# A change to a kernel

A Trainium2 kernel in raw Bass. Each change is traced through the code before it is run; then its result is given, and at the end why.

## The inputs

From the reference program:

~~~python
D_MODEL = 1024
BATCH = 1
SEQ = 128
DEPTH = 2
DEC_BATCH = 1
DEC_SEQ = 512
PAST_LEN = 128
GRID_W = 64
N_BRANCH = 4
BR_W = 512
H_A = 4
DK_A = 128
DV_A = 128
CHUNK = 64
CONV_K = 3
HY_BANDS = 16
HY_EMB = 1 + 2 * HY_BANDS
HY_FF = 64
H_C = 4
DH_C = 128
WIN_R = 8
WIN_C = 16
H_D = 4
DQK_D = 64
DV_D = 128
Q_BLOCK = 128
ROPE_BASE = 10000.0
EPS = 1e-6
N_A = 4 * BR_W + 4 * H_A
N_B = 4 * BR_W
N_C = 4 * BR_W
N_D = 4 * BR_W
N_IN = N_A + N_B + N_C + N_D
kernel_name = 'hybrid_prefix_diffusion_trunk_step'
~~~

The reference program's inputs, by name, type and shape:

~~~text
x_prompt: float32 [1, 128, 1024]
x_sample: float32 [1, 512, 1024]
state_gdn: float32 [1, 2, 2, 4, 128, 128]
cache_nat_kv: float32 [1, 2, 2, 4, 128, 128]
cache_diff_kv: float32 [1, 2, 2, 4, 128, 128]
c: float32 [1, 1024]
c_ctx: float32 [1024]
w_mod: float32 [2, 1024, 3072]
b_mod: float32 [2, 3072]
g_pre: float32 [2, 1024]
g_post: float32 [2, 1024]
w_in: float32 [2, 1024, 8208]
gdn_conv: float32 [2, 3, 1536]
gdn_a_log: float32 [2, 2, 4]
gdn_dt_bias: float32 [2, 2, 4]
gdn_norm: float32 [2, 128]
hy_conv: float32 [2, 3, 1536]
hy_w1: float32 [2, 33, 64]
hy_b1: float32 [2, 64]
hy_w2: float32 [2, 64, 64]
hy_b2: float32 [2, 64]
hy_w3: float32 [2, 64, 1024]
hy_b3: float32 [2, 1024]
hy_decay: float32 [2, 1024]
hy_skip: float32 [2, 2, 512]
nat_rpb: float32 [2, 4, 15, 31]
diff_lam: float32 [2, 4, 64]
diff_norm: float32 [2, 128]
w_branch: float32 [2, 4, 512, 1024]
w_merge: float32 [2, 1024, 4096]
b_merge: float32 [2, 4096]
w_out: float32 [2, 1024, 1024]
~~~

## The kernel

This version passes the check below. Parts that the changes do not touch are left out, as marked.

~~~python
import concourse.bass as bass
from concourse import mybir
from contextlib import ExitStack
import math
import numpy as np
DEPTH, D, NT, SAMPLE, PROMPT = 2, 1024, 640, 512, 128
HALF = NT // 2
TILES, KT, HEADS, W = 5, 8, 4, 128
GRID_W, WIN_R, WIN_C = 64, 8, 16
BANDS, HY_EMB, HY_FF = 16, 33, 64
EPS = 1e-6
LEVELS = 7
FRONT = 10
# ... lines 14 to 28 left out
def program(nc, I, O):
# ... lines 30 to 32 left out
    with ctx:
        def sb(name, shape, dt=f32):
            return ctx.enter_context(nc.sbuf_tensor(name, [shape[0], int(np.prod(shape[1:]))], dt))
# ... lines 36 to 41 left out
        h_hi, h_lo = (sb(n, [128, KT, NT], f32r) for n in ("h_hi", "h_lo"))
        h_hi_v, h_lo_v = view(h_hi, KT, NT), view(h_lo, KT, NT)
        raw_t = sb("raw", [128, MOD_RING, KT, 128])
        raw = view(raw_t, MOD_RING, KT, 128)
        w_hi_t, w_lo_t = (sb(n, [128, SPLITS, KT, 128], f32r) for n in ("w_hi", "w_lo"))
        w_hi, w_lo = view(w_hi_t, SPLITS, KT, 128), view(w_lo_t, SPLITS, KT, 128)
        y_hi_t, y_lo_t = (sb(n, [128, HEADS, NT], f32r) for n in ("y_hi", "y_lo"))
        y_hi, y_lo = view(y_hi_t, HEADS, NT), view(y_lo_t, HEADS, NT)
        merged_t = sb("merged", [128, KT, NT])
        merged = view(merged_t, KT, NT)
        tmp640 = sb("tmp640", [128, NT])
        ident, ones = sb("ident", [128, 128]), sb("ones", [128, 128])
        tri_t, strict_t = sb("tri", [128, 2, 128]), sb("strict", [128, 2, 128])
        tri, strict = view(tri_t, 2, 128), view(strict_t, 2, 128)
        level_t = sb("level", [128, 128], u8)
        level = view(level_t, 2, 64)
        blocks_t = sb("blocks", [128, 36])
        lower_16, own_16 = blocks_t[:, 0:32], blocks_t[:, 32:36]
        ident_64 = sb("ident_64", [128, 64])
        dist, w_dist = sb("dist", [128, TILES]), sb("w_dist", [128, 3])
        neg_half = sb("neg_half", [128, 16])
        tri_mid_t = sb("tri_mid", [128, 2, 128])
        tri_mid = view(tri_mid_t, 2, 128)
        fold_16 = sb("fold_16", [32, 16])
        small_t = sb("small", [128, DEPTH * HEADS, NSMALL])
        small = view(small_t, DEPTH * HEADS, NSMALL)
        vecs_t = sb("vecs", [128, DEPTH, NVEC])
        vecs = view(vecs_t, DEPTH, NVEC)
        cond_raw, cond_t = sb("cond_raw", [128, KT * 2]), sb("cond", [128, KT, 32])
        cond = view(cond_t, KT, 32)
        mods_t = sb("mod", [128, DEPTH, 24, 2])
        mods = view(mods_t, DEPTH, 24, 2)
        mod_rows_t = sb("mod_rows", [128, 2, 128])
        mod_rows = view(mod_rows_t, 2, 128)
        g_scale_t = sb("g_scale", [128, KT, 2])
        g_scale = view(g_scale_t, KT, 2)
        lam_in = sb("lam_in", [128, 256])
        lam_s = sb("lam_s", [128, 8])
        ab_w = sb("ab_w", [128, KT, 16])
        ab_both_t = sb("ab_both", [128, KT, 32], f32r)
        ab_both = view(ab_both_t, KT, 32)
        ab_s = sb("ab_s", [128, 10, 40])
        hid_t = sb("hid", [65, NT])
        hy_w12 = sb("hy_w12", [HY_FF, 2 * HY_FF])
        hid_tmp_t = sb("hid_tmp", [HY_FF, 2, NT])
        gate_sg_t = sb("gate_sg", [128, 2, NT])
        gate_sg = view(gate_sg_t, 2, NT)
# ... lines 89 to 95 stand in the diff
            def __init__(self, at=0):
                self.at = at
            def take(self, *dims):
                n = int(np.prod(dims))
# ... lines 100 to 104 left out
        M = ctx.enter_context(nc.psum_tensor("mix", [128, 2048], f32))
# ... lines 106 to 113 left out
            def at(self, layer, n):
                return layer * (self.per * self.step) + n * self.step + self.first
        def held(eng):
            eng.sem_inc(passed[eng.engine.name], 1)
# ... lines 118 to 155 left out
        A_fmm, A_fev = per_unit("A_front_mm", FRONT), per_unit("A_front_out", FRONT)
        A_rn = per_unit("A_rn")
        A_oss, A_orn = per_unit("A_oss"), per_unit("A_orn")
        A_dm, A_rest = per_unit("A_masked", 2), per_unit("A_rest")
        A_own, A_lat = per_unit("A_own_blocks", 3), per_unit("A_lat")
        A_relay = per_unit("A_relay", 6, step=16)
        A_relay_pool = per_unit("A_relay_pool", 4, step=16)
        A_q, A_qn, A_d, A_x = per_unit("A_q", 4), per_unit("A_qn", 6), per_unit("A_d", 4), per_unit("A_x", 5)
# ... lines 164 to 207 left out
        A_tmv = a.take(2 * TILES, 128)
        gate_alt = view(area, 2, NT, at=a.at - 2 * NT)
        D32, X16 = a.take(2, TILES, 32), a.take(TILES, 4, 16)
        kq = a.take(3, SP1)
        tile = lambda t: slice(CONV_TILE[t], CONV_TILE[t] + 128)
        dec = a.take(2, TILES, 128)
        decTs = [a.take(2, TILES, 128) for _ in range(2)]
# ... lines 215 to 217 left out
        XT = a.take(2, TILES, 128)
# ... lines 219 to 223 left out
        Rk, Rv, kd = (view(merged_t, 2, TILES, 128, at=i * 2 * NT) for i in range(3))
        o_tm = view(merged_t, TILES, 128, at=6 * NT)
        gram = view(gate_sg_t, TILES, 2, 128)
# ... lines 227 to 235 left out
        SP_TILES = 3
        def blocks_in(eng, t, sig):
            eng.dma_start(Z_t[8 * t:8 * t + 8, :], C16[:, t, :]).then_inc(sig.sem, sig.step)
# ... lines 239 to 243 left out
        QUARTERS = tuple((slice(32 * i, 32 * i + 32), slice(32 * (i % 2), 32 * (i % 2) + 32)) for i in range(4))
        JOIN_ORDER = (0, 1, 3, 4, 2, 6, 7, 5, 9, 8, 10, 11)
        JOIN_BRANCH = (20, 23, 25, 27)
# ... lines 247 to 253 stand in the diff
        Fi_t, Fi_p = [b_.take(2, 2, 129) for _ in range(2)], b_.take(2, 128)
        hid_eo = b_.take(4, 128)
        B_c = b_.take(3, SP1)
# ... lines 257 to 274 left out
        bias = c_.take(4, SAMPLE)
# ... lines 276 to 293 left out
        def banks(p, at=0):
# ... lines 295 to 325 left out
        def begin(eng, i):
# ... lines 327 to 329 left out
            eng.drain().then_inc(started, 1)
# ... lines 331 to 335 left out
        def _(sp):
# ... lines 337 to 345 left out
            for layer in range(DEPTH):
# ... lines 347 to 374 left out
                def relay(h):
                    sp.wait_ge(A_own.sem, A_own.at(layer, 3 * h + 2))
# ... lines 377 to 379 left out
                    sp.wait_ge(A_own.sem, A_own.at(layer, 3 * h + 3))
# ... lines 381 to 423 left out
        def _(pool):
            P = nc.gpsimd
            P.memset(neg_half[:, :], -0.5)
            held(pool)
            P.drain()
# ... lines 429 to 431 left out
            def power(layer, start_sig, n_wait, done_sig, cols, at=0):
                pool.wait_ge(start_sig.sem, start_sig.at(layer, n_wait))
                held(pool)
                P.tensor_tensor(stat[:, at:at + cols], stat[:, at:at + cols], neg_half[:, 0:cols], ALU.pow).then_inc(done_sig.sem, done_sig.step)
            def load_small(layer):
                pool.dma_start(hy_w12[0:HY_FF, :], I["w12"][layer, :, :]).then_inc(layer_in2[2].sem, layer_in2[2].step)
                pool.dma_start(feat[:, :], I["feat"]).then_inc(layer_in2[3].sem, layer_in2[3].step)
                pool.dma_start(lam_in[:, :], I["lam"][layer, :, :].to_broadcast([128, 256])).then_inc(layer_in2[0].sem, layer_in2[0].step)
                pool.dma_start(ab_w[:, :], I["ab_w"][layer, :, :]).then_inc(layer_in2[1].sem, layer_in2[1].step)
            for layer in range(DEPTH):
                if layer == 0:
                    power(layer, x_sq, 1, x_rn, 5)
                    for dst, src in ((dist, I["dist"]), (tri_t, I["tri"]), (ones, I["ones"]), (strict_t, I["strict"]), (small_t, I["small"])):
# ... lines 445 to 454 left out
                P.memset(pads, 0.0).then_inc(pad_zero.sem, pad_zero.step)
# ... lines 456 to 469 left out
                def pt(out, a_, b_):
                    return P.tensor_tensor(out, a_, b_, ALU.mult)
                def A_both(v):
                    return v.unsqueeze(1).to_broadcast([128, 2, TILES, 128])
                def A_mask(mask):
                    return mask.unsqueeze(2).to_broadcast([128, 2, TILES, 128])
                def A_head(i, h):
# ... lines 477 to 510 stand in the diff
                    pool.wait_ge(A_oss.sem, A_oss.at(layer, h + 1))
                    held(pool)
                    P.tensor_tensor(root, root, neg_half[:, 0:5], ALU.pow)
                    held(pool)
                    P.drain()
                    pt(root, root, rn_q(h)).then_inc(A_orn.sem, A_orn.step)
# ... lines 517 to 520 left out
                def A_store_done(h):
                    pool.wait_ge(A_s_out.sem, A_s_out.at(layer, h + 1))
                    held(pool)
                    P.drain().then_inc(A_stored.sem, A_stored.step)
# ... lines 525 to 527 left out
                for h in range(HEADS):
# ... lines 529 to 533 left out
                    pool.wait_ge(A_own.sem, A_own.at(layer, 3 * h + 3))
                    held(pool)
                    P.drain()
                    for t in range(SP_TILES, TILES):
# ... lines 538 to 543 stand in the diff
                    P.memset(o_tm, 0.0).then_inc(A_rest.sem, A_rest.step)
                    if h:
                        A_store_done(h - 1)
                    if h < HEADS - 1:
# ... lines 548 to 568 left out
                pool.dma_start(dec_abs, I["decay"][layer, :, :].rearrange("o (a b) -> o a b", a=4).to_broadcast([128, 4, 256])).then_inc(layer_in2[4].sem, layer_in2[4].step)
# ... lines 570 to 577 left out
                with pool.Fori(0, HEADS) as h:
                    pool.wait_ge(C["mx"].sem, C["mx"].at(layer, h * 5))
                    held(pool)
                    for r in range(SAMPLE // GRID_W):
                        e = int(r > 0)
                        at = GRID_W * (WIN_R - 2 + e - r)
                        src = I["bias"][layer, h, 64 * e:64 * e + 64, at:at + SAMPLE]
                        pool.dma_start(bias[16 * r:16 * r + 16, :, :], src.rearrange("(b i) c -> i b c", b=4)).then_inc(C["bias"].sem, C["bias"].step)
# ... lines 586 to 595 left out
                    P.drain().then_inc(C["stored"].sem, C["stored"].step)
# ... lines 597 to 618 left out
                for h in range(HEADS):
# ... lines 620 to 628 left out
                    P.drain().then_inc(Dd["stored"].sem, Dd["stored"].step)
# ... lines 630 to 654 left out
        def _(pe):
# ... lines 656 to 685 left out
            for layer in range(DEPTH):
# ... lines 687 to 820 left out
                def A_front(h, u):
# ... lines 822 to 825 left out
                    if FRONT * h + u >= 2:
                        pe.wait_ge(A_fev.sem, A_fev.at(layer, FRONT * h + u - 1))
# ... lines 828 to 849 left out
                def A_level_q(h):
                    pe.wait_ge(A_su.sem, A_su.at(layer, 5 * h))
                    if h < HEADS - 1:
                        pe.wait_ge(A_fev.sem, A_fev.at(layer, FRONT * (h + 1) + 3))
                    for d in range(2):
                        if d == 0:
                            pe.wait_ge(A_x.sem, A_x.at(layer, 5 * h + 1))
# ... lines 857 to 875 left out
                def A_mid_q(h):
                    pe.wait_ge(A_x.sem, A_x.at(layer, 5 * h + 3))
# ... lines 878 to 890 left out
                def A_last_q(h):
                    pe.wait_ge(A_x.sem, A_x.at(layer, 5 * h + 4))
# ... lines 893 to 907 left out
                def A_levels(h):
# ... lines 909 to 934 left out
                    pe.wait_ge(A_x.sem, A_x.at(layer, 5 * h + 5))
# ... lines 936 to 1177 left out
                with pe.Fori(0, HEADS) as h:
# ... lines 1179 to 1203 left out
                    for m in range(5):
# ... lines 1205 to 1213 left out
                        if m:
                            pe.wait_ge(C["pt"].sem, C["pt"].at(layer, h * 5 + m))
# ... lines 1216 to 1220 left out
                    pe.wait_ge(C["pt"].sem, C["pt"].at(layer, h * 5 + 5))
# ... lines 1222 to 1234 left out
                def D_step(i):
# ... lines 1236 to 1241 left out
                    if mixes:
                        pe.wait_ge(Dd["pt"].sem, Dd["pt"].at(layer, 9 * h + min(2 * m + 2, 9)))
# ... lines 1244 to 1382 left out
        def _(act):
# ... lines 1384 to 1388 left out
            A.drain()
# ... lines 1390 to 1399 left out
            for layer in range(DEPTH):
# ... lines 1401 to 1404 left out
                def modulated(k, src):
# ... lines 1406 to 1408 left out
                    A.activation(gate_sg[:, k % 2, 0:SAMPLE], src[:, 0:SAMPLE], ACT.Identity,
                                 scale=g_scale[:, k, 0:1], bias=mods[:, layer, k, 0:1])
                    A.activation(gate_sg[:, k % 2, SAMPLE:NT], src[:, SAMPLE:NT], ACT.Identity,
                                 scale=g_scale[:, k, 1:2], bias=mods[:, layer, k, 1:2]).then_inc(ht_raw.sem, ht_raw.step)
# ... lines 1413 to 1456 left out
                def A_hi(u):
                    split_hi(layer, base(0) + u, u)
# ... lines 1459 to 1461 left out
                def A_take(h, j):
                    to_pad(A_conv, h, j, A_block(h, j), pads[:, (3 * h + j) % 2], 1)
# ... lines 1464 to 1473 left out
                def A_front(h, u):
                    act.wait_ge(A_fmm.sem, A_fmm.at(layer, FRONT * h + u + 1))
                    src = lambda n, at=0: M[:, 512 * (u % 2) + 128 * at:512 * (u % 2) + 128 * (at + n)].rearrange("p (t c) -> p t c", c=128)
                    decT = decTs[h % 2]
                    def apart(d, t, at):
                        col = 40 * AB_NEG_MID + 20 * d + 5 * h + t
                        return A.activation(decT[:, d, t, :], src(1, at)[:, 0, :], ACT.Abs, bias=ab_s[:, col:col + 1])
                    def squares(i, sums, t, at):
                        return A.activation(A_c[:, i, tile(t)], src(1, at)[:, 0, :], ACT.Square, accum_out=sums[:, t:t + 1])
# ... lines 1483 to 1485 left out
                    elif u == 2:
                        for d in range(2):
                            apart(d, 4, d)
                        A.drain()
                        last = A.activation(decT, decT, ACT.Exp, scale=-1.0)
# ... lines 1491 to 1508 stand in the diff
                        last = copy(A_tmv[:, 5:9, :], src(4))
# ... lines 1510 to 1519 stand in the diff
                    act.wait_ge(A_relay_pool.sem, A_relay_pool.at(layer, 4 * h + 4))
                    for m in range(4):
                        last = A.activation(XY[:, 2:4, :, 16 * m:16 * m + 16], X16[:, :, 2:4, :].rearrange("p t s j -> p s t j"), ACT.Copy, scale=own_16[:, m:m + 1])
# ... lines 1523 to 1530 left out
                def A_last(h):
# ... lines 1532 to 1536 left out
                    act.wait_ge(A_x.sem, A_x.at(layer, 5 * h + 4))
                    for c in SIDES:
                        last = copy(XT[c, :, :, c], Y[c])
                    last.then_inc(A_qn.sem, A_qn.step)
                ab = lambda i: ab_s[:, 40 * i:40 * i + 40]
                def join_gate(g):
# ... lines 1543 to 1545 left out
                    elif g == 0:
                        act.wait_ge(A_dm.sem, A_dm.at(layer, 2 * HEADS))
                        act.wait_ge(A_lat.sem, A_lat.at(layer, HEADS))
                    elif g == 2:
                        act.wait_ge(A_rest.sem, A_rest.at(layer, HEADS))
                    slot = (gate_alt if g & 2 else gate_sg)[:, g % 2, :]
                    taken(A.activation(halves(slot), banks(psum_a[g % 2]), ACT.Sigmoid,
                                       bias=vecs[:, layer, V_BMERGE + g:V_BMERGE + g + 1]))
                A_take(0, 0)
                A_hi(2)
                if layer == 0:
                    lam_exp(0)
                else:
                    A_take(0, 1)
                act.wait_ge(ab_v.sem, ab_v.at(layer, 1))
                A.activation(ab(9), ab(7), ACT.Exp, scale=-1.0)
                A.activation(exp_alog[:, :], vecs[:, layer, V_ALOG:V_ALOG + 8], ACT.Exp)
                A.activation(ab(8), ab(8), ACT.Exp, scale=-1.0)
                A.drain()
                A.activation(ab(8), ab(8), ACT.Ln, bias=1.0).then_inc(ab_l.sem, ab_l.step)
                if layer:
                    A_hi(3)
                    A_silu(0)
                else:
                    A_take(0, 1)
# ... lines 1571 to 1574 left out
                if layer == 0:
                    A_hi(3)
                    A_silu(0)
                A_take(0, 2)
                for u in range(6):
                    A_front(0, u)
# ... lines 1581 to 1589 stand in the diff
                    more = h < HEADS - 1
                    if more:
                        A_take(h + 1, 0)
                        A_hi(4 * h + 6)
# ... lines 1594 to 1609 stand in the diff
                    if not more:
                        join_gate(1)
                        A_hi(19)
                    A_spread(h)
                    A_level(h)
                    if more:
                        A_take(h + 1, 2)
                        A_hi(4 * h + 8)
                        A_silu(h + 1)
                    A_mid(h)
                    A_last(h)
                    act.wait_ge(A_wt_mm.sem, A_wt_mm.at(layer, h + 1))
                    copy(Qn[:, :, 0:4, :], M[:, 0:1024].rearrange("p (d t c) -> p d t c", d=2, t=4), -1.0).then_inc(A_wt.sem, A_wt.step)
# ... lines 1623 to 1632 stand in the diff
                            join_gate(2)
                            A_hi(20)
                        if not more and n == 2:
                            sine(layer, 0)
                        if not more and n == 4:
                            join_gate(3)
                            A_hi(21)
                A.drain()
                def merge(b):
                    def pair(i, q, end):
                        n = i * 6 + (base(b) + HEADS * UNIT + 3 * q)
                        step = i * 4 + (8 * b + 2 * q)
                        for s in range(2):
                            act.wait_ge(block_done.sem, block_done.at(layer, n + s + 1))
                            act.wait_ge(merged_step.sem, merged_step.at(layer, step + s - 1))
                            taken(A.activation(halves(gate_sg[:, s, :]), banks(psum_a[s]), ACT.Sigmoid,
                                               bias=vecs[:, layer, bass.ds(i * 4 + (V_BMERGE + 8 * b + 2 * q + s), 1)]))
# ... lines 1650 to 1662 left out
                A_hi(22)
                sine(layer, 1)
                join_gate(4)
                A_hi(23)
                join_gate(5)
                A_hi(24)
                join_rows(0)
                A_hi(25)
                join_gate(6)
                A_hi(26)
                join_rows(1)
                A_hi(27)
                join_gate(7)
                A_hi(28)
                join_rows(2)
                A_hi(29)
                A_hi(30)
# ... lines 1680 to 1694 left out
                def B_gate(h):
# ... lines 1696 to 1698 left out
                    A.drain()
# ... lines 1700 to 1764 left out
                with act.Fori(0, HEADS) as h:
# ... lines 1766 to 1773 left out
                    for m in range(5):
# ... lines 1775 to 1777 left out
                        if m < 4:
                            copy(PT[:, m].rearrange("p t c -> p (t c)"), M[:, 1024:1408]).then_inc(C["pt"].sem, C["pt"].step)
                        else:
                            copy(PTp, M[:, 1536:1664]).then_inc(C["pt"].sem, C["pt"].step)
# ... lines 1782 to 1804 left out
                def D_probs(i):
                    m = i % 5
                    cols = slice(0 if m < 4 else SAMPLE, NT)
                    for j in range(2):
                        act.wait_ge(Dd["mx"].sem, Dd["mx"].at(layer, 2 * i + j + 1))
                        last = A.activation(D_p[:, i % 2, j, cols], D_scores[j][:, cols], ACT.Exp,
                                            bias=stat[:, 2 * m + j:2 * m + j + 1], accum_out=stat[:, 16 + 2 * m + j:17 + 2 * m + j])
                    last.then_inc(Dd["p"].sem, Dd["p"].step)
                def D_turned(i):
                    if i % 5 < 4:
                        act.wait_ge(Dd["first"].sem, Dd["first"].at(layer, i + 2))
                        copy(D_PT[:, 0:3, :].rearrange("p t c -> p (t c)"), M[:, NT:1024]).then_inc(Dd["pt"].sem, Dd["pt"].step)
                    t = 3 if i % 5 < 4 else 4
                    act.wait_ge(Dd["s"].sem, Dd["s"].at(layer, min(2 * i + 4, 2 * D_STEPS + 1)))
                    copy(D_PT[:, t:5, :].rearrange("p t c -> p (t c)"), M[:, 1280 + 128 * t:1920]).then_inc(Dd["pt"].sem, Dd["pt"].step)
# ... lines 1820 to 1869 left out
                def x_squares(t):
                    act.wait_ge(x_new.sem, x_new.at(layer, t + 1))
                    A.drain()
                    A.activation(tile_f32[:, t, :], x_tm[:, t, :], ACT.Square,
                                 accum_out=stat[:, X_SS + t:X_SS + t + 1]).then_inc(x_ss.sem, x_ss.step)
                def modulated_tile(t):
# ... lines 1876 to 1878 left out
                    A.drain()
                    for k in range(KT // 2 if t == 4 else KT):
                        at = 1024 * (t % 2) + 128 * k
                        last = A.activation(tile_f32[:, t, 128 * k:128 * k + 128], M[:, at:at + 128], ACT.Identity,
                                            scale=g_scale[:, k, g:g + 1], bias=mods[:, 1, k, g:g + 1])
# ... lines 1884 to 1916 left out
        def _(dve):
# ... lines 1918 to 1922 left out
            dve.drain().then_inc(cond_zero.sem, cond_zero.step)
# ... lines 1924 to 1934 left out
            def mul(out, a_, b_):
                return tt(out, a_, b_, ALU.mult)
            def add(out, a_, b_):
                return tt(out, a_, b_, ALU.add)
            def fence():
                held(dve)
                dve.drain()
# ... lines 1942 to 1962 left out
            def rms(layer, tile, sq, ss, rn, n_ss, done):
# ... lines 1964 to 1967 left out
                V.tensor_scalar(stat[:, 0:5], stat[:, 0:5], 1.0 / 128, EPS, ALU.mult, ALU.add).then_inc(ss.sem, ss.step)
                dve.wait_ge(rn.sem, rn.at(layer, n_ss))
                mul(tile, tile, per_tile(stat[:, 0:5])).then_inc(done.sem, done.step)
            for layer in range(DEPTH):
# ... lines 1972 to 1978 left out
                def lam_rest(layer):
# ... lines 1980 to 1985 left out
                    mul(lam_s[:, 5:6], lam_s[:, 5:6], vec(V_DIFF)).then_inc(lam_v.sem, lam_v.step)
# ... lines 1987 to 2018 left out
                if layer == 0:
                    dve.wait_ge(x_early.sem, 2 * x_early.step)
                    for t in range(2):
                        mul(x_n_v[:, t, :], x_tm[:, t, :], x_tm[:, t, :])
# ... lines 2023 to 2027 left out
                    V.tensor_scalar(stat[:, 0:5], stat[:, 0:5], 1.0 / D, EPS, ALU.mult, ALU.add).then_inc(x_sq.sem, x_sq.step)
# ... lines 2029 to 2061 left out
                def col(h, i, d, t):
                    at = 40 * i + 20 * d + 5 * h + t
                    return ab_s[:, at:at + 1]
                def A_lo(u):
                    split_lo(layer, base(0) + u, u)
                def A_convolve(h, j):
                    dve.wait_ge(proj_taken.sem, proj_taken.at(layer, 4 * h + j + 1))
                    convolve(A_c[:, (1, 0, 2)[j], :], h, 3 * j, A_conv, pads[:, (3 * h + j) % 2])
# ... lines 2070 to 2085 stand in the diff
                    dve.wait_ge(A_relay.sem, A_relay.at(layer, 6 * h + 3))
                    dve.wait_ge(A_relay_pool.sem, A_relay_pool.at(layer, 4 * h + 2))
                    mul(Z[:, :, 0, :], Z[:, :, 0, :], Z_beta[:, :, 0:1].to_broadcast([40, 16, 16]))
                    mul(Z[:, :, 1, :], Z[:, :, 1, :], Z_beta[:, :, 1].unsqueeze(1).to_broadcast([40, 16, 16]))
                    fence()
                    V.memset(Z_diag, -1.0)
                def A_pivots(first, end):
                    for p in range(first, end):
                        n = 15 - p
                        below = Z[:, p + 1:16, :, 0:p]
                        tmp = Z_tmp[:, 0:2 * n * p].rearrange("q (i d c) -> q i d c", i=n, d=2)
                        mul(tmp, Z[:, p + 1:16, :, p:p + 1].to_broadcast([40, n, 2, p]), Z[:, p, :, 0:p].unsqueeze(1).to_broadcast([40, n, 2, p]))
                        fence()
                        tt(below, below, tmp, ALU.subtract)
                        fence()
                def A_inverse(h):
                    V.tensor_scalar(ZO[:, :, 0:4:3, :], Z, -1.0, None, ALU.mult)
                    V.tensor_scalar(ZO[:, :, 1:3, :], Z.rearrange("p i d j -> p j d i"), -1.0, None, ALU.mult).then_inc(A_own.sem, A_own.step)
                def A_spread(h):
                    dve.wait_ge(A_relay.sem, A_relay.at(layer, 6 * h + 6))
                    dve.wait_ge(A_relay_pool.sem, A_relay_pool.at(layer, 4 * h + 4))
                    for m in range(4):
                        last = V.tensor_scalar(XY[:, 0:2, :, 16 * m:16 * m + 16], X16[:, :, 0:2, :].rearrange("p t s j -> p s t j"), own_16[:, m:m + 1], None, ALU.mult)
                    last.then_inc(A_x.sem, A_x.step)
# ... lines 2110 to 2116 stand in the diff
                    masks = [over(level[:, i, :].unsqueeze(1), TILES, 64) for i in range(2)]
                    for d in range(2):
                        dve.wait_ge(A_d.sem, A_d.at(layer, 4 * h + (d + 1)))
                        held(dve)
                        V.copy_predicated(X[:, d], masks[d], cols(1024 * d, 64))
                        V.copy_predicated(Y[:, d], masks[1 - d], cols(1024 * d + 512, 64)).then_inc(A_x.sem, A_x.step)
                def update_mid(h):
# ... lines 2124 to 2126 left out
                    last.then_inc(A_x.sem, A_x.step)
                def update_last(h):
                    dve.wait_ge(A_d.sem, A_d.at(layer, 4 * h + 4))
                    V.tensor_copy(XT[0:64, 0, :, 64:128], cols(1536, 64)[0:64])
                    V.tensor_copy(XT[64:128, 1, :, 0:64], cols(1536, 64)[64:128]).then_inc(A_x.sem, A_x.step)
# ... lines 2132 to 2157 left out
                def A_out_squares(h):
                    ss = stat[:, O_STAT:O_STAT + 5]
                    sq = tmp640[:, :].rearrange("p (t c) -> p t c", t=5)
                    fence()
                    mul(sq, o_tm, o_tm)
# ... lines 2163 to 2167 left out
                    V.tensor_scalar(ss, ss, 1.0 / 128, EPS, ALU.mult, ALU.add).then_inc(A_oss.sem, A_oss.step)
                def A_out_normed(h):
                    dve.wait_ge(A_orn.sem, A_orn.at(layer, h + 1))
                    mul(o_tm, o_tm, per_tile(stat[:, O_STAT:O_STAT + 5])).then_inc(A_o.sem, A_o.step)
# ... lines 2172 to 2176 left out
                A_convolve(0, 0)
                if layer == 0:
# ... lines 2179 to 2183 left out
                    for c, w in QUARTERS:
                        tt(lower_16[c], strict[c, 0, c], masks[c, of_16, 0, c], ALU.subtract)
# ... lines 2186 to 2188 left out
                ab = lambda i: ab_s[:, 40 * i:40 * i + 40]
# ... lines 2190 to 2193 left out
                A_lo(2)
                if layer:
                    A_convolve(0, 1)
                dve.wait_ge(ab_t.sem, ab_t.at(layer, 1))
                src = M[:, AB_AT:AB_AT + 80].rearrange("p (t d k h) -> p k d h t", t=5, d=2, k=2)
                for d in range(2):
                    add(dht(ab(6))[:, d], src[:, 0, d], over(vecs[:, layer, V_DT + 4 * d:V_DT + 4 * d + 4].unsqueeze(2), 4, 5))
# ... lines 2201 to 2207 left out
                V.reciprocal(ab(1), ab(9))
                V.scalar_tensor_tensor(ab(0).rearrange("p (a t) -> p a t", t=5), ab(6).rearrange("p (a t) -> p a t", t=5), -1.0,
                                               over(exp_alog[:, :].unsqueeze(2), 8, 5), ALU.mult, ALU.mult).then_inc(ab_v.sem, ab_v.step)
# ... lines 2211 to 2218 left out
                tt(ab(3), ab(7), ab(8), ALU.subtract).then_inc(ab_v.sem, ab_v.step)
                if layer == 0:
                    A_convolve(0, 1)
                dve.wait_ge(gc_e.sem, gc_e.at(layer, 1))
# ... lines 2223 to 2230 stand in the diff
                A_scaled(0)
                A_pivots(1, 4)
                for h in range(HEADS):
# ... lines 2234 to 2248 stand in the diff
                        A_out_normed(h - 1)
                    update(h)
                    if more:
                        A_lo(4 * h + 8)
                    update_mid(h)
                    if h:
                        A_out(h - 1, psum_a[(4 * h + 6 if more else 4 * HEADS + 1) % 2])
                    update_last(h)
                    if more:
# ... lines 2258 to 2270 stand in the diff
                            if n in (0, 3):
                                if n == 0:
                                    argument(0)
                                    argument_turns()
                                else:
                                    A_lo(20)
# ... lines 2277 to 2286 stand in the diff
                A_out_squares(HEADS - 1)
                A_lo(21)
                argument(1)
# ... lines 2290 to 2299 left out
                def merge(b):
                    def pair(i, q, ahead=True):
# ... lines 2302 to 2308 left out
                        for s in range(2):
# ... lines 2310 to 2320 left out
                            mul(halves(tmp640[:, :]), halves(gate_sg[:, s, :]), br)
# ... lines 2322 to 2351 left out
                def joined(j):
                    later = later_pair(layer, 0, j - 1) if j else None
                    for s in range(2):
# ... lines 2355 to 2364 left out
                        mul(halves(merged[:, 2 * j + s, :]), halves(gates), banks(M, 1024 * s)).then_inc(merged_step.sem, merged_step.step)
# ... lines 2366 to 2395 left out
                def B_windowed(h):
# ... lines 2397 to 2400 left out
                    mul(filt[:, 4, :], M[:, 1024:1280], win[:, 2, :]).then_inc(B_filt.sem, B_filt.step)
# ... lines 2402 to 2438 left out
                for h in range(HEADS):
                    more = h < HEADS - 1
# ... lines 2441 to 2472 left out
                with dve.Fori(0, HEADS) as h:
                    unit_lo(layer, 2, h, 4)
                    dve.wait_ge(C["bias"].sem, C["bias"].at(layer, h * 8 + 8))
# ... lines 2476 to 2518 left out
                def D_max(i):
                    m, turned = i % 5, 9 * ((i - 1) // 5) + 2 * ((i - 1) % 5)
                    first = 0 if m < 4 else SAMPLE
                    for j in range(2):
                        dve.wait_ge(Dd["s"].sem, Dd["s"].at(layer, 2 * i + j + 1))
                        if i and m:
                            dve.wait_ge(Dd["pt"].sem, Dd["pt"].at(layer, turned + j + 1))
                        elif i and j:
                            dve.wait_ge(Dd["pt"].sem, Dd["pt"].at(layer, turned + 1))
# ... lines 2528 to 2544 left out
                def D_norms(h):
# ... lines 2546 to 2552 left out
                    V.tensor_scalar(ss, ss, 1.0 / 128, EPS, ALU.mult, ALU.add).then_inc(Dd["ss"].sem, Dd["ss"].step)
                def D_normed(h):
                    dve.wait_ge(Dd["rn"].sem, Dd["rn"].at(layer, h + 1))
                    mul(d_os[h % 2], d_os[h % 2], per_tile(stat[:, D_STAT:D_STAT + 5])).then_inc(Dd["on"].sem, Dd["on"].step)
# ... lines 2557 to 2563 left out
                mul(gate_post, mods[:, layer, 16:24, :].rearrange("p k g -> p g k"),
                    over(vec(V_POST, 8).unsqueeze(1), 2, 8)).then_inc(gate_ready.sem, gate_ready.step)
# ... lines 2566 to 2612 left out
                def y_gated(t):
# ... lines 2614 to 2616 left out
                    mul(y_tm[:, t, 512:1024], out_tile[1][t], gate_b[:, int(t == 4), 512:1024]).then_inc(y_taken.sem, y_taken.step)
# ... lines 2618 to 2622 left out
                def x_mean(t):
                    dve.wait_ge(x_ss.sem, x_ss.at(1, t + 1))
                    ss = stat[:, X_SS + t:X_SS + t + 1]
                    V.tensor_scalar(ss, ss, 1.0 / D, EPS, ALU.mult, ALU.add).then_inc(x_sq.sem, x_sq.step)
# ... lines 2627 to 2695 left out
def layouts(x):
    f = lambda n: np.ascontiguousarray(np.asarray(x[n]))
    A = np.ascontiguousarray
# ... lines 2699 to 2734 left out
    bias = np.concatenate([half(1), half(0)], 2)
# ... lines 2736 to 2804 left out
~~~

## The check

Each version is built for the chip and then run in the instruction-level simulator with its race detector on. The run must end, and the outputs must be finite and agree with the reference within bounds. A version can fail by a data race, a semaphore race, a deadlock, NaN or inf, wrong values, a read of memory that it has not written, or a refusal by the build. The simulator fills memory that was never written with NaN and refuses most reads of bytes that still belong to an earlier tile. The race detector takes semaphore waits and drains, with what follows from them, as order. Queue order serves between TensorE's matmuls and transposes, except in the row-tile case below; on another engine it does not order a compute instruction's write after an earlier compute instruction's read, whatever the distance. It also counts as data races, when nothing orders them, two engines on one PSUM bank and 32-partition quadrant, reads included; two matmuls from different row tiles of one tiling mode into one bank and quadrant; and two Pool instructions in which different Q7 cores both read or both write the same 16 partitions, the cores being counted from each operand's start partition. A wait on an engine's compute instruction covers its earlier compute instructions. Most reads of SBUF or PSUM bytes last written under another tensor's name are refused, padding included.

## Change 1, to the kernel above

~~~diff
--- before.py
+++ after.py
@@ -89,7 +89,7 @@
         exp_alog = sb("exp_alog", [128, 8])
         gate_post_t = sb("gate_post", [128, 2, KT])
         gate_post = view(gate_post_t, 2, KT)
-        stat = sb("stat", [128, 64])
+        stat = sb("stat", [128, 80])
         AREA = 16800
         area = sb("area", [128, AREA])
         class Area:
@@ -247,7 +247,9 @@
         JOIN_AHEAD = ((21, 22), (24,), (26,), (28, 29))
         A_pairs = tuple((d, QUARTERS[2 * i + d][0], QUARTERS[2 * i + 1 - d][0], QUARTERS[d][1], QUARTERS[1 - d][1])
                         for d in range(2) for i in range(2))
-        BETA_SQ, O_STAT = 40, 56
+        BETA_SQ, BETA_RN, O_STAT, INV, SUMS = 40, 50, 60, 65, 70
+        beta_sq, beta_rn = (stat[:, at:at + 10].rearrange("p (d t) -> p d t", d=2) for at in (BETA_SQ, BETA_RN))
+        sums_k, sums_q = stat[:, SUMS:SUMS + 5], stat[:, SUMS + 5:SUMS + 10]
         rn_k, rn_q, rn_k_sq, rn_q_sq = (lambda h, i=i: stat[:, 20 * (h % 2) + 5 * i:20 * (h % 2) + 5 * i + 5] for i in range(4))
         b_ = Area(643)
         F_t, F_p = b_.take(2, 2, 192), b_.take(2, 128)
@@ -477,34 +479,36 @@
                     return ab_s[:, 40 * i:40 * i + 40].rearrange("p (d h t) -> p d h t", d=2, h=HEADS)[:, :, h, :]
                 def both(v):
                     return v.unsqueeze(1).to_broadcast([128, 2, TILES])
-                beta_sq = stat[:, BETA_SQ:BETA_SQ + 10].rearrange("p (d t) -> p d t", d=2)
                 def A_front(h):
-                    roots = stat[:, 20 * (h % 2):20 * (h % 2) + 10]
+                    roots, squares = (stat[:, 20 * (h % 2) + i:20 * (h % 2) + i + 10] for i in (0, 10))
                     pool.wait_ge(A_fev.sem, A_fev.at(layer, FRONT * h + 6))
                     held(pool)
-                    P.tensor_tensor(roots, roots, neg_half[:, 0:10], ALU.pow)
+                    P.tensor_tensor(roots, stat[:, SUMS:SUMS + 10], neg_half[:, 0:10], ALU.pow)
                     held(pool)
                     P.drain()
-                    pt(stat[:, 20 * (h % 2) + 10:20 * (h % 2) + 20], roots, roots)
+                    pt(squares, roots, roots)
+                    pt(beta_rn, A_head(1, h), both(rn_k(h)))
                     held(pool)
                     P.drain()
-                    pt(beta_sq, A_head(1, h), both(rn_k_sq(h)))
-                    pt(A_head(5, h), A_head(5, h), both(rn_k_sq(h)))
+                    pt(A_head(5, h), A_head(5, h), both(rn_k_sq(h))).then_inc(A_rn.sem, A_rn.step)
+                    if h == 0:
+                        P.memset(XT, 0.0)
+                    pool.wait_ge(A_own.sem, A_own.at(layer, 3 * h + 2))
+                    held(pool)
+                    for t in range(SP_TILES, TILES):
+                        blocks_in(pool, t, A_relay_pool)
+                    if h == HEADS - 1:
+                        A_masked(h)
+                def A_masked(h):
+                    decT = decTs[h % 2]
+                    if h == HEADS - 1:
+                        pool.wait_ge(A_lat.sem, A_lat.at(layer, h + 1))
+                    else:
+                        pool.wait_ge(A_x.sem, A_x.at(layer, 5 * h + 2))
+                    held(pool)
+                    pt(decT, decT, A_mask(tri))
                     held(pool)
                     P.drain()
-                    pt(A_head(1, h), A_head(1, h), both(rn_k(h))).then_inc(A_rn.sem, A_rn.step)
-                    if h == 0:
-                        P.memset(XT, 0.0)
-                    decT = decTs[h % 2]
-                    pool.wait_ge(A_own.sem, A_own.at(layer, 3 * h + 1))
-                    held(pool)
-                    pt(dec, decT, beta_sq.unsqueeze(3).to_broadcast([128, 2, TILES, 128])).then_inc(A_dm.sem, A_dm.step)
-                    pt(decT, decT, A_mask(tri))
-                    pool.wait_ge(A_own.sem, A_own.at(layer, 3 * h + 2))
-                    held(pool)
-                    P.drain()
-                    for t in range(SP_TILES, TILES):
-                        blocks_in(pool, t, A_relay_pool)
                     pt(decT, decT, A_both(gram[:, :, 1, :])).then_inc(A_dm.sem, A_dm.step)
                 def A_o_root(h):
                     root = stat[:, O_STAT:O_STAT + 5]
@@ -538,6 +542,8 @@
                         inverses_back(pool, t, A_relay_pool)
                     if h:
                         A_o_root(h - 1)
+                    if h < HEADS - 1:
+                        A_masked(h)
                     if h:
                         pool.wait_ge(A_ot.sem, A_ot.at(layer, h))
                         held(pool)
@@ -1491,18 +1497,18 @@
                     elif u == 3:
                         copy(A_tmv[:, 0:4, :], src(4))
                         for t in range(4):
-                            last = squares(0, rn_k(h), t, t)
+                            last = squares(0, sums_k, t, t)
                     elif u == 4:
                         for t in range(4):
-                            last = squares(1, rn_q(h), t, t)
+                            last = squares(1, sums_q, t, t)
                     elif u == 5:
                         copy(A_tmv[:, 4:5, :], src(1))
-                        squares(0, rn_k(h), 4, 0)
-                        squares(1, rn_q(h), 4, 1)
+                        squares(0, sums_k, 4, 0)
+                        squares(1, sums_q, 4, 1)
                         copy(gram[:, 4, :, :], src(2, 2))
                         A.drain()
-                        A.activation(rn_k(h), rn_k(h), ACT.Copy, bias=EPS)
-                        last = A.activation(rn_q(h), rn_q(h), ACT.Copy, bias=128.0 * EPS, scale=128.0)
+                        A.activation(sums_k, sums_k, ACT.Copy, bias=EPS)
+                        last = A.activation(sums_q, sums_q, ACT.Copy, bias=128.0 * EPS, scale=128.0)
                     elif u < 8:
                         last = copy(gram[:, 2 * (u - 6):2 * (u - 6) + 2, :, :].rearrange("p t j c -> p (t j) c"), src(4))
                     elif u == 8:
@@ -1510,10 +1516,22 @@
                     else:
                         last = copy(A_tmv[:, 9:10, :], src(1))
                     last.then_inc(A_fev.sem, A_fev.step)
-                def A_keys(h, out, i, d, x0=0):
+                def A_keys(h, out, i, d):
                     for t in range(TILES):
                         at = 40 * i + 20 * d + 5 * h + t
-                        A.activation(out[:, d, t, :], A_tmv[:, x0 + t, :], ACT.Identity, scale=ab_s[:, at:at + 1])
+                        A.activation(out[:, d, t, :], A_tmv[:, t, :], ACT.Identity, scale=ab_s[:, at:at + 1])
+                def A_values(h):
+                    for d in range(2):
+                        for t in range(TILES):
+                            A.activation(Rv[:, d, t, :], A_tmv[:, TILES + t, :], ACT.Identity, scale=beta_rn[:, d, t:t + 1])
+                def A_gram_rows(h, d):
+                    if d == 0:
+                        act.wait_ge(A_own.sem, A_own.at(layer, 3 * h + 1))
+                        A.drain()
+                    for t in range(TILES):
+                        last = A.activation(dec[:, d, t, :], gram[:, t, 0, :], ACT.Identity, scale=beta_sq[:, d, t:t + 1])
+                    if d:
+                        last.then_inc(A_dm.sem, A_dm.step)
                 cols = lambda at, n: M[:, at:at + 5 * n].rearrange("p (t c) -> p t c", c=n)
                 def A_spread(h):
                     act.wait_ge(A_relay.sem, A_relay.at(layer, 6 * h + 6))
@@ -1581,9 +1599,11 @@
                 A_hi(4)
                 for u in (6, 7):
                     A_front(0, u)
+                A_gram_rows(0, 0)
+                A_gram_rows(0, 1)
+                A_hi(5)
                 A_silu_v(0)
                 A_gate(0)
-                A_hi(5)
                 for u in (8, 9):
                     A_front(0, u)
                 for h in range(HEADS):
@@ -1594,16 +1614,14 @@
                         for u in range(3):
                             A_front(h + 1, u)
                         A_hi(4 * h + 7)
+                        A_take(h + 1, 1)
                     else:
                         join_gate(0)
                         A_hi(18)
                     act.wait_ge(A_rn.sem, A_rn.at(layer, h + 1))
                     for d in range(2):
                         A_keys(h, Rk, 5, d)
-                    for d in range(2):
-                        A_keys(h, Rv, 1, d, TILES)
-                    if more:
-                        A_take(h + 1, 1)
+                    A_values(h)
                     act.wait_ge(A_sb.sem, A_sb.at(layer, 5 * h))
                     for d in range(2):
                         A_keys(h, kd, 3, d)
@@ -1623,10 +1641,15 @@
                     if more:
                         A_silu_v(h + 1)
                         A_gate(h + 1)
-                        A_hi(4 * h + 9)
                     for n, units in enumerate(((), (3, 4, 5), (6, 7), (8,), (9,))):
+                        if more and n == 2:
+                            A_hi(4 * h + 9)
+                        if more and n == 3:
+                            A_gram_rows(h + 1, 1)
                         for u in units if more else ():
                             A_front(h + 1, u)
+                        if more and n == 2:
+                            A_gram_rows(h + 1, 0)
                         act.wait_ge(A_va.sem, A_va.at(layer, 5 * h + n + 1))
                         copy(vn, M[:, 1024:1280].rearrange("p (d c) -> p d c", d=2)).then_inc(A_vn.sem, A_vn.step)
                         if not more and n == 1:
@@ -2070,16 +2093,21 @@
                 def A_decays(h):
                     dve.wait_ge(A_fev.sem, A_fev.at(layer, FRONT * h + 3))
                     for c, w in QUARTERS:
-                        last = mul(D32[c], decTs[h % 2][c, :, :, c], lower_16[c].unsqueeze(1).unsqueeze(1).to_broadcast([32, 2, TILES, 32]))
-                    last.then_inc(A_own.sem, A_own.step)
+                        mul(D32[c], decTs[h % 2][c, :, :, c], lower_16[c].unsqueeze(1).unsqueeze(1).to_broadcast([32, 2, TILES, 32]))
+                def A_factor(h):
+                    dve.wait_ge(A_fev.sem, A_fev.at(layer, FRONT * h + 6))
+                    fence()
+                    V.reciprocal(stat[:, INV:INV + 5], sums_k)
+                    fence()
+                    mul(beta_sq, ab_s[:, 40:80].rearrange("p (d h t) -> p d h t", d=2, h=HEADS)[:, :, h, :],
+                        stat[:, INV:INV + 5].unsqueeze(1).to_broadcast([128, 2, TILES])).then_inc(A_own.sem, A_own.step)
                 def A_blocks(h):
                     dve.wait_ge(A_fev.sem, A_fev.at(layer, FRONT * h + 8))
-                    dve.wait_ge(A_rn.sem, A_rn.at(layer, h + 1))
                     fence()
                     for c, w in QUARTERS:
                         mul(D32[c], D32[c], gram[c, :, 0, c].unsqueeze(1).to_broadcast([32, 2, TILES, 32]))
                     V.tensor_copy(C16[:, :, 32:34].rearrange("p t d -> p d t"),
-                                  stat[:, BETA_SQ:BETA_SQ + 10].rearrange("p (d t) -> p d t", d=2))
+                                  beta_sq)
                     fence()
                     add(C16[:, :, 0:32].rearrange("p t (d j) -> p d t j", d=2), D32[:, :, :, 0:16], D32[:, :, :, 16:32]).then_inc(A_own.sem, A_own.step)
                 def A_scaled(h):
@@ -2110,7 +2138,7 @@
                 def A_lower(h):
                     dve.wait_ge(A_dm.sem, A_dm.at(layer, 2 * h + 1))
                     for d in range(2):
-                        last = mul(dec[:, d], dec[:, d], gram[:, :, 0, :])
+                        last = mul(dec[:, d], dec[:, d], decTs[h % 2][:, d])
                     last.then_inc(A_lat.sem, A_lat.step)
                 cols = lambda at, n: M[:, at:at + 5 * n].rearrange("p (t c) -> p t c", c=n)
                 def update(h):
@@ -2223,8 +2251,9 @@
                 mul(ab(5), ab(1), ab(2)).then_inc(ab_done.sem, ab_done.step)
                 A_lo(3)
                 A_convolve(0, 2)
+                A_decays(0)
+                A_factor(0)
                 A_lo(4)
-                A_decays(0)
                 A_blocks(0)
                 A_lower(0)
                 A_lo(5)
@@ -2234,15 +2263,14 @@
                     more = h < HEADS - 1
                     if more:
                         A_lo(4 * h + 6)
-                    A_pivots(4, 9)
+                    A_pivots(4, 15)
+                    A_inverse(h)
                     A_lo(4 * h + 7 if more else 18)
-                    A_pivots(9, 15)
-                    A_inverse(h)
-                    if more:
-                        A_convolve(h + 1, 0)
                     if h:
                         A_out_squares(h - 1)
                     A_spread(h)
+                    if more:
+                        A_convolve(h + 1, 0)
                     if more:
                         A_convolve(h + 1, 1)
                     if h:
@@ -2258,13 +2286,9 @@
                         A_convolve(h + 1, 2)
                     if h:
                         split_y(h - 1, A_y, False)
-                    if more:
-                        A_lo(4 * h + 9)
-                    else:
+                    if not more:
                         A_lo(19)
                     dve.wait_ge(A_rest.sem, A_rest.at(layer, h + 1))
-                    if more:
-                        A_decays(h + 1)
                     for n in range(5):
                         A_step(h, n)
                         if not more:
@@ -2277,10 +2301,14 @@
                             elif n == 1:
                                 argument_rest()
                             continue
-                        if n == 1:
+                        if n == 0:
+                            A_decays(h + 1)
+                            A_factor(h + 1)
+                        elif n == 1:
                             A_blocks(h + 1)
                         elif n == 2:
                             A_lower(h + 1)
+                            A_lo(4 * h + 9)
                         elif n == 3:
                             A_scaled(h + 1)
                             A_pivots(1, 4)
~~~

### Trace

1. Hunks in order.
 - `stat` grows from 64 to 80 fp32 columns, 64 bytes per partition.
 - Columns: `BETA_SQ` 40-49, new `BETA_RN` 50-59, `O_STAT` 60-64 (was 56-60), `INV` 65-69, `SUMS` 70-79.
 - Pool `A_front`: roots now come from `SUMS`; `beta_rn` is new; `dec` leaves Pool; masking becomes `A_masked`, called later, except for the last head.
 - ACT: squares go to `sums_k` and `sums_q`; `A_values` and `A_gram_rows` are new; `A_hi` and `A_take` calls move.
 - DVE: `A_factor` is new; `A_blocks` loses its `A_rn` wait; `A_lower` multiplies by `decT`; calls move.
 - No hunk touches PE or SP.

2. Columns of `stat`. Roots and squares of two heads fill 0-39, `beta_sq` 40-49, `beta_rn` 50-59, `O_STAT` 60-64, `INV` 65-69, `SUMS` 70-79. Nothing overlaps, and 80 is the end. The positions of `X_SS` and `D_STAT` are not visible. They fitted in 64 columns, and their printed uses lie in other phases.

3. First writes. `sums_k` columns 0-3 are written at u=3 and column 4 at u=5; `sums_q` columns 0-3 at u=4 and column 4 at u=5. After `A.drain()`, the two Copy activations rewrite all ten, and `A_fev` rises to 10h+6. Pool waits for 10h+6 before the pow, and `A_factor` waits for `FRONT * h + 6`. No NaN is read here.

4. Are the sums overwritten too early? ACT writes head h+1's u=3 in the n=1 trip of head h. It has by then waited `A_rn` h+1, after Pool's pow, and `A_own` 3h+1, after DVE's reciprocal. Both readers are finished.

5. Arithmetic. The old value was beta * rn_k², with rn_k = (sum+EPS)^-0.5. The new one is beta * 1/(sum+EPS), the same number. `A_head(1,h)` now stays plain beta, and `A_factor` reads it as `ab_s[:, 40:80]`, the same slice. `Rv` uses `beta_rn`, equal to the former in-place product. `dec` was decT*beta_sq*gram and is now gram*beta_sq*decT. The values agree, provided that decT is unmasked when `A_lower` reads it.

6. Does masking come after `A_lower`? For h=0..2, Pool waits `A_x` 5h+2. Per head `A_x` counts spread (1), two updates (2, 3), mid (4) and last (5). Count 5h+2 is therefore `update(h)`'s first half, later in DVE's order than `A_lower(h)`. For h=3 Pool waits `A_lat` 4, which `A_lower(3)` itself raises. `A_decays(h)` reads decT earlier still. The mask cannot precede those reads.

7. `A_dm` now has two incrementing engines. Head 0: ACT makes 1, Pool makes 2; head 1: ACT 3, Pool 4. Could ACT's head 1 increment arrive before Pool's head 0 one? `A_gram_rows(1,0)` waits `A_own` 4, from `A_factor(1)`. DVE reaches that after `A_rest` 1, raised by a Pool memset that follows `A_masked(0)`. The increments are ordered. For the last head Pool's 8 follows `A_lat` 4, which follows count 7. No semaphore race appears.

8. `A_own`: factor 3h+1, blocks 3h+2, inverse 3h+3, all on DVE and in that order. The relay waits still name the right events.

9. RAW on one engine. `A_factor` has fences before the reciprocal and before the product. `A_blocks` fences before reading `beta_sq` and D32. `A_gram_rows` drains ACT before reading gram; d=1 follows that drain without a newer gram write. Pool drains between pow and products, and between the two mask products. The drain dropped before `blocks_in` guarded no Pool output read by the DMA: C16 comes from DVE, waited by `A_own` 3h+2.

10. Reuse. `beta_sq` h+1 is written after `A_lower(h)` waited for ACT's rows of h. `beta_rn` h+1 follows `A_fev` 10(h+1)+6, which ACT raises after `A_values(h)`. `dec` h+1 is written by ACT at n=2 (d=0) and n=3 (d=1), after `A_wt_mm` h+1, whose PE work follows the level solves.

11. Gram reuse. Is ACT's u=5 write of head h+1's gram, at n=1, ordered after Pool's `A_masked(h)` read? The former cover, ACT's wait on `A_relay_pool` 4h+4, now comes before that read. What remains includes `A_wt_mm` h+1, the wait on `A_fmm` for u=5 and `A_va` 5h+1, all from PE. PE must consume the masked decT for step 0, but where it waits relative to front unit 3 is left out. The suspicion stays open, without a printed line that makes it a fault.

12. Last head: `join_gate(0)` writes gate_sg, which holds gram, and waits `A_dm` 8 and `A_lat` 4. Pool's early `A_masked(3)` supplies 8 without needing `A_x`, so ACT is not waiting on its own later spread. The special case prevents that cycle.

13. Start-up cycles. ACT's `A_gram_rows(0,0)` waits `A_own` 1; DVE needs `A_fev` 6, already raised by ACT. `A_lo(4)` moves behind `A_factor(0)`. `A_hi(4)` already stood after unit 5 on ACT, so PE cannot need block 4 before unit 5.

14. Loop cycles, h=0. DVE's n=0 waits `A_fev` 16, ACT's unit 5 at n=1, after the vn copy of step 0. The old code had the same distance: DVE n=1 waited for units at ACT n=2. At n=2 `A_lower(1)` waits `A_dm` 3, raised at the start of ACT's n=3, after vn of step 2; nothing there waits on a later DVE step. Pool's `A_masked(h)` follows `A_o_root(h-1)`, which `A_out_normed(h-1)` needs before `update(h)`, so no cycle there.

15. `A_lo(4h+9)` moves behind `A_lower(h+1)` at n=2. If PE used unit 4h+9 before step 2, this would hang. That unit belongs to head h+2, block 1, taken in the next trip. PE's position for it is left out, so no fault follows.

16. Moved convolutions. `A_take(h+1,1)` fills pads parity (3h+4)%2, opposite to j=0's (3h+3)%2. `A_convolve(h+1,0)` after spread still precedes ACT's `A_take(h+1,2)`, which comes after `A_level`. The order remains workable.

17. Legality: the scales are fp32 [128,1] views in SBUF, all operands of Pool are in SBUF, and the DVE views have matching shapes. Nothing is refused.

18. Weighing. No certain fault was found. The riskiest new access is the late Pool read of gram (step 11), which rests on a PE wait that is left out; second is the later `A_lo(4h+9)`. For the in-place mask itself, `A_x.at(layer, 5 * h + 2)` closes the hazard. The forecast is a pass, with a data race as the main alternative.

Verdict before the run: it passes the check (chance of passing: 68 in 100).

### Result

The version passed the check. It also gave the right result on a Trainium2 chip.

## Why change 1 passed

A near version produced NaN or inf:

~~~text
NonfiniteError: mix has 11910 nonfinite elements, 36.346435546875%
~~~

From that version to this one:

~~~diff
--- before.py
+++ after.py
@@ -2139,5 +2139,5 @@
                     dve.wait_ge(A_dm.sem, A_dm.at(layer, 2 * h + 1))
                     for d in range(2):
-                        last = mul(dec[:, d], dec[:, d], gram[:, :, 0, :])
+                        last = mul(dec[:, d], dec[:, d], decTs[h % 2][:, d])
                     last.then_inc(A_lat.sem, A_lat.step)
                 cols = lambda at, n: M[:, at:at + 5 * n].rearrange("p (t c) -> p t c", c=n)
~~~

The change swaps which factor goes into `dec` first. Formerly Pool wrote `decT` times `beta_sq` and DVE multiplied by gram. Now `A_gram_rows` writes gram scaled by `beta_sq`, so DVE must supply the decay: `mul(dec[:, d], dec[:, d], decTs[h % 2][:, d])`. With `beta_sq` computed in `A_factor`, the product is the old one.

The near version kept `gram[:, :, 0, :]` there. It formed `beta_sq` times gram squared with no decay, of raw keys. Its message, 11910 nonfinite elements in `mix`, the PSUM tensor, fits a solve that grows without bound; which product overflowed first is not shown. 11910 at 36.346435546875% means 32768 elements, or 128 by 256, the shape of `M[:, 1024:1280]`; that this was the read is likely, not stated.

The line is right only while `decT` is unmasked. Pool masks it in place after `A_x.at(layer, 5 * h + 2)`, raised by `update(h)` behind `A_lower(h)` on DVE, and for the last head after `A_lat`. The deciding rule is the code's own algebra and these waits.

The trace in hindsight. The forecast was right. Step 5 decided it by matching the three factors; step 6 closed the mask with `A_x` 5h+2 and `A_lat` 4, and both recount correctly. Step 15 is false in part: "That unit belongs to head h+2, block 1" holds for h=0 and 1, but at h=2 unit 4h+9 is 17, beyond the 16 units of four heads. Step 11 rested on left-out PE lines, as did step 15's hang and step 10's reuse of `dec`; step 2 could not see `X_SS` and `D_STAT`. The pass settles these doubts for the checker: no gram race, no hang. The chip run gave the right result, which alone does not prove the gram order.

To carry over. When a product is regrouped across engines, multiply out every factor at the final write, and check that any operand masked in place is still unmasked at its new reader.
